# A change to a kernel

A Trainium2 kernel in Tile for eight cores. Each change is traced through the code before it is run; then its result is given, and at the end why.

## The inputs

From the reference program:

~~~python
D_MODEL = 1024
BATCH = 1
SEQ = 512
DEPTH = 2
HEAD_DIM = 64
MIX_WIDTH = D_MODEL
FOURIER_WIDTH = MIX_WIDTH // 2
N_HEADS = (MIX_WIDTH - FOURIER_WIDTH) // HEAD_DIM
N_KV_HEADS = 2
KV_GROUP = N_HEADS // N_KV_HEADS
WINDOW = 128
BLOCK = 128
ROPE_THETA = 10000.0
D_FF = 2816
CONV_WIDTH = 3
EPS = 1e-6
Q_COLS = N_HEADS * HEAD_DIM
KV_COLS = N_KV_HEADS * HEAD_DIM
IN_COLS = FOURIER_WIDTH + Q_COLS + 2 * KV_COLS
kernel_name = "hybrid_fourier_swa_convffn_encoder"
_drawn_inputs = setup_float32
def setup_float32(seed: int = 0) -> dict:
    key = jax.random.key(0)
    ks = jax.random.split(key, 16)
    f32 = jnp.float32
    res_scale = (2.0 * DEPTH) ** -0.5
    def nrm(k, shape, scale):
        return jax.random.normal(k, shape, f32) * scale
    return {
        "x": nrm(ks[0], (BATCH, SEQ, D_MODEL), 1.0),
        "norm1": 1.0 + nrm(ks[1], (DEPTH, D_MODEL), 0.02),
        "w_in": nrm(ks[2], (DEPTH, D_MODEL, IN_COLS), D_MODEL ** -0.5),
        "w_fourier": nrm(ks[3], (DEPTH, FOURIER_WIDTH, FOURIER_WIDTH), FOURIER_WIDTH ** -0.5),
        "b_fourier": nrm(ks[4], (DEPTH, FOURIER_WIDTH), 0.02),
        "q_norm": 1.0 + nrm(ks[5], (DEPTH, HEAD_DIM), 0.02),
        "k_norm": 1.0 + nrm(ks[6], (DEPTH, HEAD_DIM), 0.02),
        "sink": nrm(ks[7], (DEPTH, N_HEADS), 0.5),
        "g_fourier_out": 1.0 + nrm(ks[8], (DEPTH, FOURIER_WIDTH), 0.02),
        "g_attn_out": 1.0 + nrm(ks[9], (DEPTH, Q_COLS), 0.02),
        "w_o": nrm(ks[10], (DEPTH, MIX_WIDTH, D_MODEL), MIX_WIDTH ** -0.5 * res_scale),
        "norm2": 1.0 + nrm(ks[11], (DEPTH, D_MODEL), 0.02),
        "w_up": nrm(ks[12], (DEPTH, D_MODEL, 2 * D_FF), D_MODEL ** -0.5),
        "conv_w": nrm(ks[13], (DEPTH, CONV_WIDTH, 2 * D_FF), CONV_WIDTH ** -0.5),
        "conv_b": nrm(ks[14], (DEPTH, 2 * D_FF), 0.02),
        "w_down": nrm(ks[15], (DEPTH, D_FF, D_MODEL), D_FF ** -0.5 * res_scale),
    }
def setup_float32(seed=0):
    import zlib
    import numpy as np
    out = dict(_drawn_inputs(seed))
    spreads = {}
    factors = {'norm1': 3.169,
     'b_fourier': 3.3,
     'q_norm': 6.724,
     'k_norm': 7.362,
     'sink': 8.0,
     'g_fourier_out': 6.714,
     'g_attn_out': 5.834,
     'norm2': 5.515,
     'conv_b': 5.217}
    for name, (base, spread) in spreads.items():
        noise = np.random.default_rng([zlib.crc32(name.encode()), seed]).standard_normal(out[name].shape)
        drawn = base * np.exp(spread * noise) if base else spread * noise
        out[name] = __import__('jax').numpy.asarray(drawn.astype(out[name].dtype))
    for name, factor in factors.items():
        out[name] = (out[name] * factor).astype(out[name].dtype)
    return out
def setup_inputs():
    return {k: jnp.asarray(v).astype(jnp.bfloat16) for k, v in setup_float32(0).items()}
~~~

## The kernel

This version passes the check below. Parts that the changes do not touch are left out, as marked.

~~~python
import numpy as np
import ml_dtypes
import concourse.bass as bass
from concourse import mybir
BF = mybir.dt.bfloat16
HF = mybir.dt.float16
F32 = mybir.dt.float32
I32 = mybir.dt.int32
ACTF = mybir.ActivationFunctionType
ALU = mybir.AluOpType
ALL = ("core_a", "core_b", "hbm")
GROUPS = [list(range(8))]
# ... lines 13 to 17 left out
def _consts():
# ... lines 19 to 21 left out
    gtok = np.array([[[_tok(r, 4 * p + g) for g in range(4)] for p in range(16)] for r in range(8)]).reshape(128, 4)
    idx = np.arange(n)
    ang = 2.0 * np.pi * ((idx[:, None] * idx[None, :]) % n) / n
    C = np.cos(ang) / np.sqrt(n)
    S = np.sin(ang) / np.sqrt(n)
    dft = np.stack([C, -S], 0).reshape(2, 4, 128, n).transpose(2, 0, 1, 3)
    seq = np.zeros((8, 128, 4, 2, 64), np.float32)
    for r in range(8):
        seq[r, :, :, 0, :] = C[gtok][:, :, own[r]]
        seq[r, :, :, 1, :] = S[gtok][:, :, own[r]]
    d = 64
    inv = 1.0 / (10000.0 ** (np.arange(0, d, 2, dtype=np.float32) / d))
    a = own[:, None, :].astype(np.float32) * inv[None, :, None]
    cos = np.cos(a)
    sin = np.sin(a)
    cos64 = np.concatenate([cos, cos], 1)
    sin64 = np.concatenate([-sin, sin], 1)
    rope = np.stack([np.concatenate([cos64, cos64], 1), np.concatenate([sin64, sin64], 1)], 2)
    natural = own.reshape(-1)
    maskT = np.where(np.abs(own[:, :, None] - natural[None, None, :]) <= 128, 0.0, NEG)
    perm = np.zeros((128, 128))
    for i in range(128):
        j = i + 32 if (i % 64) < 32 else i - 32
        perm[j, i] = 1.0
    blk = np.zeros((128, 128))
    blk[:64, :64] = 1.0 / 64
    blk[64:, 64:] = 1.0 / 64
    eye = np.eye(128)
    dup = np.zeros((128, 128))
    swp = np.zeros((128, 128))
    for i in range(128):
        dup[i % 64, i] = 1.0
        swp[(i % 64 + 32) % 64, i] = 1.0
    mats = np.stack([eye, perm, blk, dup, swp], 1)
    selw = np.zeros((128, 136), np.float32)
    bck = np.zeros((8, 4, 128), np.float32)
    for hh in range(2):
        selw[64 * hh:64 * hh + 64, 8 + hh] = 1.0 / 64
        for j in range(4):
            bck[2 * j + hh, j, 64 * hh:64 * hh + 64] = 1.0
    return {
        "dft": dft.reshape(128, -1).astype(bf),
        "seq": seq.reshape(8 * 128, 512).astype(bf),
        "rope": rope.reshape(8 * 128, 128).astype(np.float32),
        "maskT": maskT.reshape(8 * 64, 512).astype(np.float16),
        "mats": mats.reshape(128, -1).astype(bf),
        "selw": selw.astype(np.float16),
        "bck": bck.reshape(8, -1).astype(np.float16),
    }
def kernel(tc, ins, outs):
    nc = tc.nc
    K = {k: nc.inline_tensor(v, name="cst_" + k) for k, v in _consts().items()}
    out = outs[0]
    pid = nc.sync.partition_id()
    from contextlib import ExitStack
    with ExitStack() as st:
        cp = st.enter_context(tc.sbuf_pool(name="const", bufs=1))
        wp = st.enter_context(tc.sbuf_pool(name="wts", bufs=1))
        ap = st.enter_context(tc.sbuf_pool(name="act", bufs=1))
        tp = st.enter_context(tc.sbuf_pool(name="tmp", bufs=1))
        tq = st.enter_context(tc.sbuf_pool(name="tmp2", bufs=2))
        pools = {t: st.enter_context(tc.psum_pool(name="ps" + t, bufs=n)) for t, n in (("a", 2), ("t", 4), ("b", 1), ("s", 1))}
        def ct(shape, dt, name):
            return cp.tile(shape, dt, name=name)
        dma = nc.sync.dma_start
        mats = ct([128, 5, 128], BF, "mats")
        nc.scalar.dma_start(out=mats[:].rearrange("p a b -> p (a b)"), in_=K["mats"][:, :])
        eye, perm, blk64, dupm, swpm = [mats[:, i, :] for i in range(5)]
        cmat = ct([128, 4, 128], BF, "cmat")
        one1k, one512, one1, epsm = [cmat[:, i, :] for i in range(4)]
        hi = float(ml_dtypes.bfloat16(1e-6))
        for ap_, v in ((one1k, 1.0 / 1024), (epsm, 0.0), (epsm[0:1], hi), (epsm[32:33], 1e-6 - hi),
                       (one512, 1.0 / 512), (one1, 1.0)):
            nc.vector.memset(ap_, v)
        prow1 = ct([16, 128], BF, "prow1")
        nc.scalar.dma_start(out=prow1[:], in_=ins["norm1"][:, :].rearrange("l (k p) -> (l k) p", p=128))
        xr = ct([64, 1024], BF, "xr")
# ... lines 99 to 104 stand in the diff
        for l in range(2):
            W[l]["up"] = wp.tile([128, 8, 2, 352], BF, name=f"wup{l}")
            W[l]["dn"] = wp.tile([128, 3, 1024], BF, name=f"wdn{l}")
        def load_in(l, parts):
            wi = ins["w_in"][l].rearrange("(k p) c -> p k c", p=128)
            res = []
            for nm in parts:
                lo, n = {"kv": (1024, 256), "u": (0, 512), "q": (512, 512)}[nm]
                W[l][nm] = wp.tile([128, 8, n], BF, name="w" + nm)
                for c in range(0, n, 256 if nm == "u" else n):
                    d = 256 if nm == "u" else n
                    res.append(dma(out=W[l][nm][:, :, c:c + d], in_=wi[:, :, lo + c:lo + c + d]))
            return res
        bfp = [ct([128, 512], BF, f"bfp{l}") for l in range(2)]
        for l in range(2):
            nc.gpsimd.memset(bfp[l][:], 0.0)
        def load_f(l):
            W[l]["f"] = wp.tile([128, 4, 512], BF, name="wf")
            return [dma(out=W[l]["f"][:], in_=ins["w_fourier"][l].rearrange("(k p) c -> p k c", p=128)),
                    dma(out=bfp[l][0:1, :], in_=ins["b_fourier"][l:l + 1, :])]
        def load_o(l):
            W[l]["of"] = wp.tile([128, 4, 1024], BF, name="wof")
            W[l]["oa"] = wp.tile([128, 4, 1024], BF, name="woa")
            return [dma(out=W[l]["of"][:], in_=ins["w_o"][l, 0:512, :].rearrange("(k p) c -> p k c", p=128))] + [
                dma(out=W[l]["oa"][64 * hh:64 * hh + 64],
                    in_=ins["w_o"][l, 512 + 256 * hh:768 + 256 * hh, :].rearrange("(i d) c -> d i c", d=64))
                for hh in range(2)]
        def load_up(l, gvs=(0, 1)):
            wu_ = ins["w_up"][l].rearrange("(k p) f -> p k f", p=128)
            return [dma(out=W[l]["up"][:, :, gv, :], in_=wu_[:, :, bass.ds(pid * 352 + 2816 * gv, 352)]) for gv in gvs]
        def load_dn(l):
            wd_ = ins["w_down"][l]
            return [dma(out=W[l]["dn"][:, 0:2, :], in_=wd_[0:256, :].rearrange("(j p) c -> p j c", p=128)),
                    dma(out=W[l]["dn"][0:96, 2, :], in_=wd_[256:352, :])]
        load_in(0, ["kv"])
        prowq = ct([4, 64], BF, "prowq")
        dma(out=prowq[0:2, :], in_=ins["q_norm"][:, :])
# ... lines 142 to 148 stand in the diff
        nc.gpsimd.memset(bck[:], 0.0)
        dma(out=bck[0:8].rearrange("p a b -> p (a b)"), in_=K["bck"][:, :])
        seq = ct([128, 4, 128], BF, "seq")
        dma(out=seq[:].rearrange("p a b -> p (a b)"), in_=K["seq"][bass.ds(pid * 128, 128), :])
        kkt = ct([128, 2, 2, 512], HF, "kkt")
        kk = [[kkt[:, l, hh, :] for hh in range(2)] for l in range(2)]
        qq = ct([128, 2, 4, 64], HF, "qq")
        def load_mask(l):
            return [dma(out=kkt[o, l, hh, :], in_=K["maskT"][bass.ds(pid * 64, 64), :])
                    for hh, o in ((0, slice(64, 128)), (1, slice(0, 64)))]
        load_mask(0)
# ... lines 160 to 179 stand in the diff
        selb_eye = ct([128, 128], HF, "eyh")
        nc.gpsimd.tensor_copy(selb_eye[:], eye)
        for hh, o in ((0, slice(64, 128)), (1, slice(0, 64))):
            nc.gpsimd.tensor_scalar(qq[o, hh], eye[o, o].unsqueeze(1).to_broadcast([64, 4, 64]), -NEG, None, ALU.mult)
        def psum(shape, dt=F32, tag="a"):
            return pools[tag].tile(shape, dt, name="p" + tag, tag=tag)
        def warm(n, tag="t"):
            pw = psum([128, 512], F32, tag)
            for _ in range(n):
                nc.tensor.matmul(pw[:], eye, mats[:, 0:4, :], start=True, stop=True)
        def gate(d):
            tc.add_manual_dep(d.ins, cc.last_trigger.ins.name,
                              mybir.DependencyInfo(mybir.DependencyClass.Sync, mybir.DependencyReason.DATA),
                              reason="bulk load after the send")
        st.enter_context(tc.manual_schedule(engines={mybir.EngineType.PE, mybir.EngineType.Activation}))
        nc.scalar.activation(dum[:, 2:3], ones64[:, 0:1], ACTF.Sqrt)
        xT = ap.tile([128, 8, 64], F32, name="xT0")
        pn_ = psum([128, 16], BF, "s")
        nc.tensor.transpose(pn_[:], prow1[:], eye[0:16, 0:16])
        par1 = ct([128, 16], F32, "par1")
        nc.scalar.copy(par1[:], pn_[:])
        for e in range(2):
            pt = psum([128, 4, 64], BF)
            for k in range(4):
                nc.tensor.transpose(pt[:, k, :], xr[:, 512 * e + 128 * k:512 * e + 128 * k + 128], eye[0:64, 0:64])
            nc.vector.tensor_copy(xT[:, 4 * e:4 * e + 4], pt[:])
        sinkf = ct([128, 8], F32, "sinkf")
        nsink = ct([128, 8], F32, "nsink")
        par = ct([128, 128], F32, "par")
        cpar = ct([128, 6, 8], F32, "cpar")
        ctab = ct([128, 2, 2, 2, 64], F32, "ctab")
        def params_qk():
# ... lines 212 to 238 stand in the diff
                for j in range(3):
                    sz = 128 if j < 2 else 96
                    nc.tensor.transpose(pc_[0:sz, 3 * gv + j, :], crow[:, gv, 128 * j:128 * j + sz], eye[0:8, 0:8])
            cv_, pv_ = [t_[:].rearrange("p (g j) c -> p g j c", g=2) for t_ in (cpar, pc_)]
            nc.scalar.copy(cv_[:, :, 0:2], pv_[:, :, 0:2])
            nc.scalar.copy(cv_[0:96, :, 2], pv_[0:96, :, 2])
        def newton(pss, out_dt, name):
            v = tp.tile([128, 64], F32, name="nv_" + name)
            y = tp.tile([128, 64], F32, name="ny_" + name)
            z = tp.tile([128, 64], out_dt, name="nz_" + name)
            t = tp.tile([128, 64], F32, name="nt_" + name)
            V = nc.vector
            V.tensor_scalar(y[:].bitcast(I32), pss.bitcast(I32), -0.5, 1597463007.0, ALU.mult, ALU.add)
            for it in range(2):
                V.tensor_tensor(t[:], y[:], y[:], ALU.mult)
                V.scalar_tensor_tensor(t[:], t[:], -0.5, pss, ALU.mult, ALU.mult)
                V.scalar_tensor_tensor((z if it else y)[:], t[:], 1.5, y[:], ALU.add, ALU.mult)
            return z
        def root(pss, out_dt, name):
            rt = tp.tile([128, 64], F32, name="rt_" + name)
            nc.scalar.activation(rt[:], pss, ACTF.Sqrt)
            z = tp.tile([128, 64], out_dt, name="rz_" + name)
# ... lines 261 to 277 stand in the diff
            if after:
                after()
            h = ap.tile([128, nk, 64], HF, name=hname)
            hk = nk // 2
            for e in range(2):
                sl = slice(hk * e, hk * e + hk)
                nc.vector.tensor_tensor(h[:, sl], xg[:, sl], rs[:].unsqueeze(1).to_broadcast([128, hk, 64]), ALU.mult)
                if each:
                    each(e, h[:, sl])
            return h
        def dummy(f, col):
            nc.scalar.activation(dum[:, col:col + 1], ones64[:, 0:1], f)
        uvs = [ap.tile([64, 642], BF, name=f"uvs{l}") for l in range(2)]
        uvg = [ap.tile([128, 4, 642], BF, name=f"uvg{l}") for l in range(2)]
        ks = [ap.tile([128, 64], HF, name=f"ks{l}") for l in range(2)]
        hg = [ap.tile([128, 2, 8, 4, 64], HF, name=f"hg{l}") for l in range(2)]
        dp = [ap.tile([128, 8, 4, 64], BF, name=f"dp{e}") for e in range(2)]
        dg = [ap.tile([128, 2, 8, 256], BF, name=f"dg{l}") for l in range(2)]
        og = [dg[0][0:64].rearrange("p e r c -> p (e r c)"), hg[0][0:64].rearrange("p e r k c -> p (e r k c)").bitcast(BF)]
        og = [o.rearrange("p (r c) -> p r c", r=8) for o in og]
        shared = [t for l in range(2) for t in (uvg[l][:], kk[l][0][0:64], kk[l][1][64:128], hg[l][:], dg[l][:])]
        cc = st.enter_context(tc.collective(replica_groups=GROUPS, shared_outs=shared, sems=20))
        semi = iter(cc.sems)
        def bcast(dst, src, **kw):
            s = next(semi)
            inc = cc.remote_dma_broadcast_einops(dst, src, remote_sem=s, **kw)
            cc.wait_inc(s, inc, acquire=[dst])
        for l in range(2):
# ... lines 306 to 312 stand in the diff
                nc.scalar.activation(sq[:], psx[:], ACTF.Square)
                nc.scalar.copy(kb[:], psx[:])
                t1 = tp.tile([128, n, 64], F32, name=f"t1_{n}")
                t2 = tp.tile([128, n, 64], F32, name=f"t2_{n}")
                cb = [ctab[:, l, qi, cs, :].unsqueeze(1).to_broadcast([128, n, 64]) for cs in range(2)]
                nc.vector.tensor_tensor(t1[:], kb[:], cb[0], ALU.mult)
                def sums():
                    pss = psum([128, 64], F32, "s")
                    nc.tensor.matmul(pss[:], epsm, ones64[:], start=True, stop=False)
                    for i in range(n):
                        nc.tensor.matmul(pss[:], sumw(i), sq[:, i, :], start=False, stop=(i == n - 1))
                    prot = psum([128, n, 64], F32, "t")
                    nc.tensor.matmul(prot[:].rearrange("p a b -> p (a b)"), perm, kb[:].rearrange("p a b -> p (a b)"),
                                     start=True, stop=True)
                    nc.vector.tensor_tensor(t2[:], prot[:], cb[1], ALU.mult)
                    nc.vector.tensor_tensor(t1[:], t1[:], t2[:], ALU.add)
                    return pss
                return t1, sums
# ... lines 331 to 347 stand in the diff
            if l == 0:
                for d in load_rest():
                    gate(d)
            else:
                for d in load_o(1) + load_up(1, (1,)) + load_dn(1):
                    gate(d)
            for e in range(2):
                psu = psum([64, 256], F32, "t")
                for k in range(8):
# ... lines 357 to 394 stand in the diff
                pS = psum([128, 512])
# ... lines 396 to 409 stand in the diff
                for hh in range(2):
                    nc.tensor.matmul(t_[:, 256 * hh:256 * hh + 256],
# ... lines 412 to 417 stand in the diff
            scoresT(1)
            scores(2)
            neg_max(0)
            scoresT(2)
# ... lines 422 to 427 stand in the diff
                    for cs in range(2):
                        nc.tensor.matmul(psf[:, m, :], dft[m // 2][:, cs, c, 128 * (m % 2):128 * (m % 2) + 128],
# ... lines 430 to 453 stand in the diff
                for hh in range(2):
                    for p in range(2):
                        nc.tensor.matmul(pY[:, p, hh, :], PT[g][:, 256 * hh + 128 * p:256 * hh + 128 * p + 128],
                                         uvg[l][:, g, 512 + 65 * hh:577 + 65 * hh],
                                         start=(g == 0 and hh == 0 and p == 0),
                                         stop=(g == 3 and hh == 1 and p == 1))
            den = tp.tile([128, 2, 2], F32, name="den")
            nc.vector.tensor_tensor(den[:], pY[:, :, :, 64], es[:].rearrange("q (hh p) -> q p hh", p=2), ALU.add)
            nc.vector.reciprocal(den[:], den[:])
            yq = tp.tile([128, 2, 2, 64], HF, name="yq")
            nc.vector.tensor_tensor(yq[:], pY[:, :, :, 0:64], den[:].unsqueeze(3).to_broadcast([128, 2, 2, 64]), ALU.mult)
            yas = []
            for c in range(2):
                ya = psum([128, 4, 64], HF, "t")
                for p in range(2):
                    nc.tensor.transpose(ya[:, 2 * p:2 * p + 2, :].rearrange("p a b -> p (a b)"),
                                        yq[:, p].rearrange("q h d -> q (h d)"), selb_eye[:])
                yas.append(ya)
            yan = ap.tile([128, 4, 64], HF, name="yan")
            nc.vector.tensor_tensor(yan[:], yas[0][:], par[:, 40 + 4 * l:44 + 4 * l].unsqueeze(2).to_broadcast([128, 4, 64]),
                                    ALU.mult)
            sqa = tp.tile([128, 4, 64], BF, name="sq4")
            nc.scalar.activation(sqa[:], yas[1][:], ACTF.Square)
            pso = psum([128, 8, 64], F32, "b")
            for m in range(8):
                for c in range(4):
                    nc.tensor.matmul(pso[:, m, :], w["of"][:, c, 128 * m:128 * m + 128], yfn[:, c, :],
                                     start=(c == 0), stop=(c == 3))
                if m == 3:
                    pss = psum([128, 64], F32, "s")
                    nc.tensor.matmul(pss[:], epsm, ones64[:], start=True, stop=False)
                    for k in range(4):
                        nc.tensor.matmul(pss[:], one512, sqa[:, k, :], start=False, stop=(k == 3))
                    ra = root(pss[:], F32, "a")
            xf = ap.tile([128, 8, 64], F32, name="xf")
            nc.vector.tensor_tensor(xf[:], xT[:], pso[:], ALU.add)
            x2 = ap.tile([128, 8, 64], F32, name="x2")
            ta = tp.tile([128, 8, 64], F32, name="ta")
            for e in range(2):
                pso = psum([128, 4, 64], F32, "a")
                for m in range(4):
                    for c in range(4):
                        m0 = 512 * e + 128 * m
                        nc.tensor.matmul(pso[:, m, :], w["oa"][:, c, m0:m0 + 128], yan[:, c, :],
                                         start=(c == 0), stop=(c == 3))
                sl = slice(4 * e, 4 * e + 4)
                nc.vector.tensor_tensor(ta[:, sl], pso[:], ra[:].unsqueeze(1).to_broadcast([128, 4, 64]), ALU.mult)
# ... lines 501 to 513 stand in the diff
            def up(ti, e):
                j, gv = tiles[ti]
                sz = 128 if j < 2 else 96
                if e == 0:
                    pu[ti] = psum([128, 512], F32, "t")
                for k in range(4):
                    nc.tensor.matmul(pu[ti][0:sz, :], w["up"][:, 4 * e + k, gv, 128 * j:128 * j + sz], hv[:, e, k],
                                     start=(e == 0 and k == 0), stop=(e == 1 and k == 3))
            acts, cvs = [], {}
            def conv(ti):
                j, gv = tiles[ti]
                sz = 128 if j < 2 else 96
                p_ = pu[ti]
                cp_ = cpar[0:sz, 3 * gv + j, :]
                ctap = [cp_[:, 3 * l + t:3 * l + t + 1] for t in range(3)]
                t = tq.tile([128, 512], F32, name="cv%d" % gv)
                nc.scalar.activation(t[0:sz, :], p_[0:sz, :], ACTF.Identity, bias=cp_[:, 6 + l:7 + l], scale=ctap[1])
                nc.vector.scalar_tensor_tensor(t[0:sz, 1:512], p_[0:sz, 0:511], ctap[0],
                                               t[0:sz, 1:512], ALU.mult, ALU.add)
                nc.vector.scalar_tensor_tensor(t[0:sz, 0:511], p_[0:sz, 1:512], ctap[2],
                                               t[0:sz, 0:511], ALU.mult, ALU.add)
                if gv == 0:
                    cvs[j] = t
                else:
                    sg = tq.tile([128, 512], F32, name="sg")
                    nc.scalar.activation(sg[0:sz, :], cvs[j][0:sz, :], ACTF.Silu)
                    cvs[j] = sg
                    at = tp.tile([128, 512], BF, name=f"at{j}")
                    eng = nc.vector if j == 2 else nc.gpsimd
                    eng.tensor_tensor(at[0:sz, :], cvs[j][0:sz, :], t[0:sz, :], ALU.mult)
                    acts.append(at)
            for ti in range(3):
                up(ti, 0)
            for ti in range(3):
                up(ti, 1)
                conv(ti)
            for ti in range(3, 6):
                up(ti, 0)
                up(ti, 1)
                conv(ti)
            dummy(ACTF.Sqrt, 2)
            pds = {}
            def down(m, js):
                if js[0] == 0:
                    pds[m] = psum([128, 512], F32, "aabstttt"[m])
                for j in js:
                    sz = 128 if j < 2 else 96
                    nc.tensor.matmul(pds[m][:], w["dn"][0:sz, j, 128 * m:128 * m + 128], acts[j][0:sz, :],
                                     start=(j == 0), stop=(j == 2))
            def evac(m):
                dst = dp[m // 4][:].rearrange("p s m (h f) -> p m h s f", h=2)[:, m % 4]
                src = pds[m][:].rearrange("p (h s f) -> p h s f", h=2, s=8)
                if m % 2:
                    nc.vector.tensor_copy(dst, src)
                else:
                    nc.scalar.copy(dst, src)
            def a2a(e):
                bcast(dg[l][:, e], dp[e][:].rearrange("p s m f -> p s (m f)"), rearrange="R p S c -> S p R c")
            for m in range(7):
                down(m, (0, 1))
            for m in range(8):
                down(m, (2,) if m < 7 else (0, 1, 2))
                evac(m)
                if m == 3:
                    a2a(0)
            a2a(1)
            xT = ap.tile([128, 8, 64], F32 if l == 0 else BF, name=f"xT{l + 1}")
            for k0, k1 in ((0, 4), (4, 6), (6, 8)):
                e, n, c0 = k0 // 4, k1 - k0, 64 * (k0 % 4)
                px = psum([128, n, 64], F32, "a" if e else "b")
                for r in range(8):
                    nc.tensor.matmul(px[:].rearrange("p a b -> p (a b)"), eye, dg[l][:, e, r, c0:c0 + 64 * n],
                                     start=(r == 0), stop=(r == 7))
                sl = slice(k0, k1)
                nc.vector.tensor_tensor(xT[:, sl], x2[:, sl], px[:], ALU.add)
                if l == 0:
                    if e == 0:
                        warm(5)
                    continue
                po = psum([64, 128 * n], BF, "t")
                for k in range(n):
                    nc.tensor.transpose(po[:, 128 * k:128 * k + 128], xT[:, k0 + k, :], eye)
# ... lines 596 to 603 left out
~~~

## The check

Each version is built for the chip and then run in the instruction-level simulator with its race detector on. The run must end, and the outputs must be finite and agree with the reference within bounds. A version can fail by a data race, a semaphore race, a deadlock, NaN or inf, wrong values, a read of memory that it has not written, or a refusal by the build. The simulator fills memory that was never written with NaN and refuses most reads of bytes that still belong to an earlier tile. Tile gives a tile its slot at its first write; tiles of one tag take their slots in the order in which the code first writes them, while other ready work may be reordered; a deadlock over slots is found when the kernel is built.

## Change 1, to the kernel above

~~~diff
--- before.py
+++ after.py
@@ -99,6 +99,7 @@
         x2d = ins["x"][0]
         for h in range(2):
             dma(out=xr[32 * h:32 * h + 32, :], in_=x2d[bass.ds(pid * 32 + 256 * h, 32), :])
+        prow2 = ct([16, 128], BF, "prow2")
         prow = ct([128, 128], BF, "prow")
         nc.gpsimd.memset(prow[:], 0.0)
         W = [{}, {}]
@@ -142,7 +143,7 @@
         dma(out=prowq[2:4, :], in_=ins["k_norm"][:, :])
         rope = ct([128, 2, 64], F32, "rope")
         dma(out=rope[:].rearrange("p a b -> p (a b)"), in_=K["rope"][bass.ds(pid * 128, 128), :])
-        load_in(0, ["u", "q"])
+        load_in(0, ["q", "u"])
         selw = ct([128, 136], HF, "selw")
         dma(out=selw[:], in_=K["selw"][:, :])
         bck = ct([128, 4, 128], HF, "bck")
@@ -160,20 +161,22 @@
         sinkb = ct([128, 16], BF, "sinkb")
         sk = ins["sink"].tensor if hasattr(ins["sink"], "tensor") else ins["sink"]
         dma(out=sinkb[:], in_=bass.AP(tensor=sk, offset=0, ap=[[0, 128], [1, 16]]))
-        dma(out=prow[32:40, :], in_=ins["g_fourier_out"][:, :].rearrange("l (k p) -> (l k) p", p=128))
-        for l in range(2):
-            for hh in range(2):
-                dma(out=prow[40 + 4 * l:44 + 4 * l, 64 * hh:64 * hh + 64],
-                    in_=ins["g_attn_out"][l, 256 * hh:256 * hh + 256].rearrange("(i d) -> i d", d=64))
-        dma(out=prow[16:32, :], in_=ins["norm2"][:, :].rearrange("l (k p) -> (l k) p", p=128))
+        dft = [ct([128, 2, 4, 256], BF, f"dft{e}") for e in range(2)]
         crow = ct([8, 2, 352], BF, "crow")
-        dma(out=crow[0:6], in_=ins["conv_w"][:, :, :].rearrange("l t (g c) -> (l t) g c", g=2)[:, :, bass.ds(pid * 352, 352)])
-        dma(out=crow[6:8], in_=ins["conv_b"][:, :].rearrange("l (g c) -> l g c", g=2)[:, :, bass.ds(pid * 352, 352)])
-        dft = [ct([128, 2, 4, 256], BF, f"dft{e}") for e in range(2)]
         def load_rest():
             r = [dma(out=dft[e][:], in_=K["dft"][:, :].rearrange("p (a b c) -> p a b c", a=2, b=4)[:, :, :, 256 * e:256 * e + 256])
                  for e in range(2)]
-            return r + load_f(0) + load_o(0) + load_up(0) + load_dn(0)
+            r += load_f(0)
+            r.append(dma(out=prow[32:40, :], in_=ins["g_fourier_out"][:, :].rearrange("l (k p) -> (l k) p", p=128)))
+            for l in range(2):
+                for hh in range(2):
+                    r.append(dma(out=prow[40 + 4 * l:44 + 4 * l, 64 * hh:64 * hh + 64],
+                                 in_=ins["g_attn_out"][l, 256 * hh:256 * hh + 256].rearrange("(i d) -> i d", d=64)))
+            r += load_o(0)
+            r.append(dma(out=prow2[:], in_=ins["norm2"][:, :].rearrange("l (k p) -> (l k) p", p=128)))
+            r.append(dma(out=crow[0:6], in_=ins["conv_w"][:, :, :].rearrange("l t (g c) -> (l t) g c", g=2)[:, :, bass.ds(pid * 352, 352)]))
+            r.append(dma(out=crow[6:8], in_=ins["conv_b"][:, :].rearrange("l (g c) -> l g c", g=2)[:, :, bass.ds(pid * 352, 352)]))
+            return r + load_up(0) + load_dn(0)
         ones64 = ct([128, 64], BF, "ones64")
         nc.vector.memset(ones64[:], 1.0)
         dum = ct([128, 4], F32, "dum")
@@ -212,27 +215,33 @@
             parq = ct([64, 4], BF, "parq")
             pp_ = psum([64, 4], BF, "t")
             nc.tensor.transpose(pp_[:], prowq[:], eye[0:4, 0:4])
-            nc.scalar.copy(parq[:], pp_[:])
+            nc.vector.tensor_copy(parq[:], pp_[:])
             pq_ = psum([128, 2, 4], F32, "t")
             for a_ in range(2):
                 nc.tensor.matmul(pq_[:, a_, :], (dupm, swpm)[a_][0:64, :], parq[:], start=True, stop=True)
             gq = ct([128, 2, 4], F32, "gq")
-            nc.scalar.copy(gq[:], pq_[:])
+            nc.vector.tensor_copy(gq[:], pq_[:])
             for l in range(2):
-                for qi in range(2):
+                for qi in (1, 0):
                     for cs in range(2):
                         nc.gpsimd.tensor_scalar(ctab[:, l, qi, cs, :], rope[:, cs, :],
                                                 gq[:, cs, 2 * qi + l:2 * qi + l + 1],
                                                 0.125 if qi == 0 else 1.0, ALU.mult, ALU.mult)
-        def params_rest():
+        def params_sink():
             for i2 in range(2):
                 hs = slice(64 * i2, 64 * i2 + 64)
                 src = sinkb[hs].rearrange("p (c i) -> p i c", i=2)[:, i2]
-                nc.scalar.copy(sinkf[hs], src)
-                nc.scalar.mul(nsink[hs], src, -1.0)
+                nc.vector.tensor_copy(sinkf[hs], src)
+                nc.vector.tensor_scalar(nsink[hs], src, -1.0, None, ALU.mult)
+        def params_rest():
             pp_ = psum([128, 128], BF, "t")
             nc.tensor.transpose(pp_[:], prow[:], eye)
-            nc.scalar.copy(par[:], pp_[:])
+            nc.vector.tensor_copy(par[:], pp_[:])
+        par2 = ct([128, 16], F32, "par2")
+        def params_norm2():
+            pp_ = psum([128, 16], BF, "t")
+            nc.tensor.transpose(pp_[:], prow2[:], eye[0:16, 0:16])
+            nc.vector.tensor_copy(par2[:], pp_[:])
         def params_conv():
             pc_ = psum([128, 6, 8], BF, "t")
             for gv in range(2):
@@ -261,17 +270,26 @@
             with nc.allow_low_precision(reason="the factor is a matmul operand"):
                 nc.vector.reciprocal(z[:], rt[:])
             return z
-        def norm(src, nk, ones, g, hname, rs_fn=root, nwarm=0, after=None, each=None, parts=None):
+        def norm(src, nk, ones, g, hname, rs_fn=root, nwarm=0, after=None, each=None, parts=None, pre=None, dve=False):
             sq = tp.tile([128, nk, 64], BF, name="sq" + str(nk))
+            if dve:
+                yc = tp.tile([128, nk, 64], HF, name="yc")
+                nc.vector.tensor_copy(yc[:], src)
+                src = yc[:]
             xg = tp.tile([128, nk, 64], F32, name="xg" + str(nk))
             pss = psum([128, 64], F32, "s")
             nc.tensor.matmul(pss[:], epsm, ones64[:], start=True, stop=False)
             for k0, k1 in parts or ([(0, 4)] if nk == 4 else [(0, 4), (4, 8)]):
                 sl, hk = slice(k0, k1), k1 - k0
-                nc.scalar.activation(sq[:, sl], src[:, sl], ACTF.Square)
+                if dve:
+                    nc.vector.tensor_tensor(sq[:, sl], src[:, sl], src[:, sl], ALU.mult)
+                else:
+                    nc.scalar.activation(sq[:, sl], src[:, sl], ACTF.Square)
                 (nc.gpsimd if nk == 8 else nc.vector).tensor_tensor(xg[:, sl], src[:, sl], g[:, sl].unsqueeze(2).to_broadcast([128, hk, 64]), ALU.mult)
                 for k in range(k0, k1):
                     nc.tensor.matmul(pss[:], ones, sq[:, k, :], start=False, stop=(k == nk - 1))
+            if pre:
+                pre()
             if nwarm:
                 warm(nwarm)
             rs = rs_fn(pss[:], F32, "n")
@@ -306,7 +324,8 @@
             w = W[l]
             uv65 = uvs[l][:, 512:642].rearrange("t (h c) -> t h c", h=2)
             nc.gpsimd.memset(uv65[:, :, 64:65], 1.0)
-            h = norm(xT[:], 8, one1k, par1[:, 8 * l:8 * l + 8], "h1", nwarm=4, parts=[(0, 4), (4, 6), (6, 8)] if l else None)
+            h = norm(xT[:], 8, one1k, par1[:, 8 * l:8 * l + 8], "h1", nwarm=4, parts=[(0, 4), (4, 6), (6, 8)] if l else None,
+                     pre=None if l else params_qk)
             def rotate(psx, n, qi, sumw):
                 kb = tp.tile([128, n, 64], HF, name=f"kb{n}")
                 sq = tp.tile([128, n, 64], HF, name=f"sqk{n}")
@@ -331,17 +350,32 @@
             psk = psum([128, 1, 64])
             for k in range(8):
                 nc.tensor.matmul(psk[:, 0, :], w["kv"][:, k, 0:128], h[:, k, :], start=(k == 0), stop=(k == 7))
-            if l == 0:
-                params_qk()
             tk, ksums = rotate(psk, 1, 1, lambda i: blk64)
             psv = psum([64, 2, 64], F32, "b")
-            for k in range(8):
-                nc.tensor.matmul(psv[:].rearrange("t a b -> t (a b)"), h[:, k, :], w["kv"][:, k, 128:256],
-                                 start=(k == 0), stop=(k == 7))
-            pssk = ksums()
+            def v_proj():
+                for k in range(8):
+                    nc.tensor.matmul(psv[:].rearrange("t a b -> t (a b)"), h[:, k, :], w["kv"][:, k, 128:256],
+                                     start=(k == 0), stop=(k == 7))
+            if l == 0:
+                v_proj()
+            psq = psum([128, 4, 64])
+            for i in range(4):
+                if i == 2 * l:
+                    pssk = ksums()
+                    rk = root(pssk[:], F32, "k")
+                    nc.vector.tensor_tensor(ks[l][:], tk[:, 0, :], rk[:], ALU.mult)
+                for hh in range(2):
+                    c0 = 256 * hh + 64 * i
+                    for k in range(8):
+                        nc.tensor.matmul(psq[64 * hh:64 * hh + 64, i, :], w["q"][:, k, c0:c0 + 64],
+                                         h[:, k, :], start=(k == 0), stop=(k == 7))
+            tq_, qsums = rotate(psq, 4, 0, lambda i: selw[:, 8 - 2 * i:136 - 2 * i])
+            if l == 1:
+                v_proj()
+            pssq = qsums()
             nc.scalar.copy(uv65[:, :, 0:64], psv[:])
-            rk = root(pssk[:], F32, "k")
-            nc.vector.tensor_tensor(ks[l][:], tk[:, 0, :], rk[:], ALU.mult)
+            rq = root(pssq[:], HF, "q")
+            dummy(ACTF.Exp, 3)
             for hh in range(2):
                 hs = slice(64 * hh, 64 * hh + 64)
                 bcast(kk[l][hh][hs, :].rearrange("p (r f) -> p r f", r=8), ks[l][hs, :], repeat="R p f -> S p R f")
@@ -357,38 +391,17 @@
                     nc.tensor.matmul(psu[:], h[:, k, :], w["u"][:, k, 256 * e:256 * e + 256], start=(k == 0), stop=(k == 7))
                 if e == 0:
                     nc.scalar.copy(uvs[l][:, 0:256], psu[:])
+                    pbk = psum([128, 4, 64], F32, "t")
+                    for i in range(4):
+                        nc.tensor.matmul(pbk[:, i, :], bck[:, i, :], rq[:], start=True, stop=True)
+                    for hh in range(2):
+                        hs = slice(64 * hh, 64 * hh + 64)
+                        nc.vector.tensor_tensor(qq[hs, hh], tq_[hs], pbk[hs], ALU.mult)
                 else:
                     nc.vector.tensor_copy(uvs[l][:, 256:512], psu[:])
+                    warm(3, "a")
                 cs_ = slice(0, 256) if e == 0 else slice(256, 642)
                 bcast(uvg[l][:, :, cs_], uvs[l][:, cs_], repeat="R (p g) c -> S (R p) g c", sizes={"g": 4})
-            psq = psum([128, 4, 64])
-            for i in range(4):
-                for hh in range(2):
-                    c0 = 256 * hh + 64 * i
-                    for k in range(8):
-                        nc.tensor.matmul(psq[64 * hh:64 * hh + 64, i, :], w["q"][:, k, c0:c0 + 64],
-                                         h[:, k, :], start=(k == 0), stop=(k == 7))
-            tq_, qsums = rotate(psq, 4, 0, lambda i: selw[:, 8 - 2 * i:136 - 2 * i])
-            warm(3, "a")
-            pssq = qsums()
-            rq = root(pssq[:], HF, "q")
-            dummy(ACTF.Exp, 3)
-            warm(3, "a")
-            pbk = psum([128, 4, 64], F32, "t")
-            for i in range(4):
-                nc.tensor.matmul(pbk[:, i, :], bck[:, i, :], rq[:], start=True, stop=True)
-            for hh in range(2):
-                hs = slice(64 * hh, 64 * hh + 64)
-                nc.vector.tensor_tensor(qq[hs, hh], tq_[hs], pbk[hs], ALU.mult)
-            if l == 0:
-                params_rest()
-            psz = psum([128, 4, 128], F32, "b")
-            for c in range(4):
-                for g in range(4):
-                    nc.tensor.matmul(psz[:, c, :], uvg[l][:, g, 128 * c:128 * c + 128], seq[:, g, :],
-                                     start=(g == 0), stop=(g == 3))
-            zt = tp.tile([128, 4, 128], BF, name="zt")
-            nc.scalar.copy(zt[:], psz[:])
             mx = tp.tile([128, 4], F32, name="mx")
             def scores(ix):
                 hh, p = ix // 2, ix % 2
@@ -396,14 +409,15 @@
                 nc.tensor.matmul(pS[:], qq[:, hh, 2 * p:2 * p + 2, :], kk[l][hh], start=True, stop=True)
                 nc.vector.tensor_reduce(mx[:, ix:ix + 1], pS[:], mybir.AxisListType.X, ALU.max)
             mb = tp.tile([128, 4], BF, name="mb")
+            mf = tp.tile([128, 4], F32, name="mf")
             D = tp.tile([128, 4, 128], BF, name="D")
             es = tp.tile([128, 4], F32, name="es")
             def neg_max(hh):
                 cs_ = slice(2 * hh, 2 * hh + 2)
-                nc.vector.scalar_tensor_tensor(mb[:, cs_], mx[:, cs_], -1.0, nsink[:, 4 * l + 2 * hh:4 * l + 2 * hh + 2],
+                nc.vector.scalar_tensor_tensor(mf[:, cs_], mx[:, cs_], -1.0, nsink[:, 4 * l + 2 * hh:4 * l + 2 * hh + 2],
                                                ALU.mult, ALU.min)
-                nc.vector.tensor_tensor(D[:, cs_], eye.unsqueeze(1).to_broadcast([128, 2, 128]),
-                                        mb[:, cs_].unsqueeze(2).to_broadcast([128, 2, 128]), ALU.mult)
+                for ix in range(2 * hh, 2 * hh + 2):
+                    nc.scalar.activation(D[:, ix, :], eye, ACTF.Copy, scale=mf[:, ix:ix + 1])
             pT = []
             def scoresT(g):
                 t_ = psum([128, 512], F32, "t")
@@ -412,6 +426,8 @@
                                      kk[l][hh].rearrange("p (q g) -> p g q", g=4)[:, g],
                                      qq[:, hh].rearrange("p a b -> p (a b)"), start=(hh == 0), stop=False)
                 pT.append(t_)
+            if l == 0:
+                params_sink()
             scores(0)
             scores(1)
             scoresT(0)
@@ -422,6 +438,24 @@
             scoresT(3)
             scores(3)
             neg_max(1)
+            nc.vector.tensor_copy(mb[:], mf[:])
+            nc.vector.tensor_tensor(es[:], sinkf[:, 4 * l:4 * l + 4], mb[:], ALU.add)
+            nc.scalar.activation(es[:], es[:], ACTF.Exp)
+            psz = psum([128, 4, 128], F32, "b")
+            for c in range(4):
+                for g in range(4):
+                    nc.tensor.matmul(psz[:, c, :], uvg[l][:, g, 128 * c:128 * c + 128], seq[:, g, :],
+                                     start=(g == 0), stop=(g == 3))
+            zt = tp.tile([128, 4, 128], BF, name="zt")
+            nc.vector.tensor_copy(zt[:], psz[:])
+            PT = []
+            def exps(gs):
+                for g in gs:
+                    nc.tensor.matmul(pT[g][:], one1, D[:].rearrange("p a b -> p (a b)"), start=False, stop=True)
+                    P = tp.tile([128, 512], BF, name=f"PT{g}")
+                    nc.scalar.activation(P[:], pT[g][:], ACTF.Exp)
+                    PT.append(P)
+            exps(range(4))
             psf = psum([128, 4, 64], F32, "b")
             for m in range(4):
                 for c in range(4):
@@ -430,24 +464,16 @@
                                          zt[:, c, 64 * cs:64 * cs + 64], start=(c == 0 and cs == 0),
                                          stop=(c == 3 and cs == 1))
             fb = tp.tile([128, 4, 64], BF, name="fb")
-            nc.scalar.copy(fb[:], psf[:])
-            nc.vector.tensor_tensor(es[:], sinkf[:, 4 * l:4 * l + 4], mb[:], ALU.add)
-            nc.scalar.activation(es[:], es[:], ACTF.Exp)
-            PT = []
-            def exps(gs):
-                for g in gs:
-                    nc.tensor.matmul(pT[g][:], one1, D[:].rearrange("p a b -> p (a b)"), start=False, stop=True)
-                    P = tp.tile([128, 512], BF, name=f"PT{g}")
-                    nc.scalar.activation(P[:], pT[g][:], ACTF.Exp)
-                    PT.append(P)
-            exps(range(4))
+            nc.vector.tensor_copy(fb[:], psf[:])
+            if l == 0:
+                params_rest()
             psy = psum([128, 4, 64], F32, "b")
             for m in range(4):
                 nc.tensor.matmul(psy[:, m, :], bfp[l][:, 128 * m:128 * m + 128], ones64[:], start=True, stop=False)
                 for c in range(4):
                     nc.tensor.matmul(psy[:, m, :], w["f"][:, c, 128 * m:128 * m + 128], fb[:, c, :],
                                      start=False, stop=(c == 3))
-            yfn = norm(psy[:], 4, one512, par[:, 32 + 4 * l:36 + 4 * l], "yfn", rs_fn=newton,
+            yfn = norm(psy[:], 4, one512, par[:, 32 + 4 * l:36 + 4 * l], "yfn", rs_fn=newton, dve=True,
                        after=lambda: dummy(ACTF.Sqrt, 2))
             pY = psum([128, 2, 2, 65], F32, "a")
             for g in range(4):
@@ -501,13 +527,15 @@
                 nc.vector.tensor_tensor(x2[:, sl], xf[:, sl], ta[:, sl], ALU.add)
             def send(e, hs):
                 bcast(hg[l][:, e], hs, repeat="R p k f -> S p R k f")
-            norm(x2[:], 8, one1k, par[:, 16 + 8 * l:24 + 8 * l], "h2", nwarm=8, each=send,
+            if l == 0:
+                params_norm2()
+            norm(x2[:], 8, one1k, par2[:, 8 * l:8 * l + 8], "h2", nwarm=6, each=send,
                  after=lambda: dummy(ACTF.Silu, 0))
             if l == 0:
-                for d in load_in(1, ["kv", "u", "q"]) + load_mask(1) + load_f(1) + load_up(1, (0,)):
+                for d in load_in(1, ["kv", "q", "u"]) + load_mask(1) + load_f(1) + load_up(1, (0,)):
                     gate(d)
                 params_conv()
-            warm(8)
+            warm(4)
             hv = hg[l][:].rearrange("p e r k (h f) -> p e k h r f", h=2)
             tiles = [(j, gv) for j in range(3) for gv in range(2)]
             pu = {}
~~~

### Trace

1. The hunks in order.
- `prow2` [16,128] BF joins pool "const".
- `load_in(0, ["q", "u"])` swaps the order of two loads.
- `g_fourier_out`, `g_attn_out`, `norm2`, `conv_w` and `conv_b` move into `load_rest`, so they are gated. `norm2` now lands in `prow2`.
- `params_qk` copies on VectorE and fills ctab for k first. `params_rest` splits into `params_sink`, `params_rest` and `params_norm2` (`par2`, tag "t").
- `norm` gains `pre` and `dve` (new tile `yc`).
- `psq` (tag "a") moves ahead of the kk broadcasts, with `ksums` inside its loop. `v_proj` (tag "b") changes place by layer.
- `pbk` (tag "t") moves into the u loop, and `warm(3, "a")` moves too.
- `mf` is added, and D comes from ScalarE.
- psz, exps and psf are reordered, and several evacuations go to VectorE.
- h2 uses `par2`, warm counts shrink, and layer 1 loads kv, q, u.

2. Who writes the moved parameters? `prow` is zeroed on GpSimd, then rows 32:40 and 40:48 arrive by DMA. Rows 16:32 stay zero instead of holding norm2. Reads of `par` are columns 32+4l to 36+4l and 40+4l to 44+4l, so 32 to 47. No remaining printed read uses columns 16:32, because h2 takes `par2[:, 8 * l:8 * l + 8]`. The norm2 rearrangement gives row 8l+k, so layer 1 reads 8:16, and the transpose of [16,128] into [128,16] matches. The `params_rest` call now stands before `norm(psy...)`, ahead of the first `par` read; `params_norm2` stands ahead of h2. Each layout is right.

3. Can the gate close a cycle? `gate(d)` makes each load wait for the last kk trigger. That trigger needs `ks[0]`, hence `tk`, `rk`, `h` and `w["kv"]`, and ctab from `rope` and `prowq`. All those loads are written before `load_rest` and are not gated. `w["q"]` is also loaded in `load_in(0, ["q", "u"])`, ungated. `sinkb`, `selw`, `bck` and the mask are ungated too. First uses of gated data are `dft` in psf, then prow, of, prow2, crow. Those come after the kk sends, so no cycle arises.

4. Does `params_qk` inside `norm` run before its operands exist? It is called for l=0 only, after the sum matmuls. It takes two "t" banks, evacuated by `parq` and `gq` on VectorE. PSUM to SBUF on VectorE is legal, and neither copy waits on later PE work. The k column of `gq` is 2+l, matching rows 2:4 of `prowq`; ctab is traced before `rotate` reads it.

5. Projection order on PE, l=0: psk, psv, then ksums at i=0 (`2 * l`), q for i=0 to 3, qsums. At l=1: psk, q for i=0 and 1, ksums, q for 2 and 3, psv, qsums. ScalarE at l=1: Square and copy of psk, rk's Sqrt, Square and copy of psq, uv65 copy, rq's Sqrt. Each needs only PE work printed ahead of it. Tag "s" goes norm pss, pssk, pssq: rs and rk read the first two before pssq's matmuls must write. The single "b" bank for psv at l=1 was last the layer-0 px, freed by the xT addition.

6. Does ksums disturb open psq sums? Each (i, hh) group finishes k=7 before the next, and ksums falls between groups, writing an "s" and a "t" bank. psq sits in "a". The PSUM rule about `first_mm` clearing a bank applies per bank and quadrant, so no open sum is cleared.

7. Tag "a", two slots: psk 0, psq 1, warm 0, then four pS alternating, then pY. psq is read by ScalarE before qsums. The warm tile has no reader. The pS banks are released by the max reductions. No PE write needs a release that lies behind it.

8. Tag "t": prot k, prot q, psu0, pbk, psu1, then four pT. psu0 is freed by the ScalarE copy, pbk by the two qq products, psu1 by a VectorE copy. The new risk is `params_rest`, which needs a "t" slot while all four are pT. The transpose follows `exps(range(4))`; each Exp needs only its matmul and D, so a slot comes free.

9. D on ScalarE: `activation(D[:, ix, :], eye, ACTF.Copy, scale=mf[:, ix:ix + 1])`. ScalarE takes a [128,1] scale pointer; mf is fp32. `neg_max(0)` waits on scores 0 and 1, and `neg_max(1)` on 2 and 3, all earlier on PE than exps. The diagonal is mf rounded to bf16 on output, and `mb` is the same rounding by `tensor_copy`, so `es` and P use the same shift. mf columns 0:2 and 2:4 are both written before the whole `mb` copy. `params_sink` precedes both users and fills both halves, 8 columns each.

10. Tag "b": psv, psz, psf, psy, pso. Evacuations are uv65, zt, fb and yc, each traced before the next tile. psz reads uvg after both broadcasts' waits. Could the e=1 broadcast send 256:642 without v? The uv65 copy is now after pssq but still before the u loop, and Tile sees its write of uvs.

11. `dve=True`: yc is HF, written from psy, then squared with matching start partitions; the product goes to bf16. psy values are of the order of a few, far inside fp16. Tag sq4 is shared with `sqa` as earlier in the kernel; sqa's write comes after this norm's sum matmuls, so no slot cycle.

12. Semaphores: per layer two for kk, two for uvg, two for hg and two for dg, 16 of 20 before the closing output lines. Their order is unchanged. qq's layer-1 write follows layer-0 score reads by tracked dependencies.

13. Space, bytes per partition: weights 75,776; constants about 28,264; act 66,344; tmp about 24,264; tmp2 12,288. The sum is about 206,936 against about 212,800, with the closing output lines unseen; a bf16 [64,1024] row there would add 2,048. Growth is 256+64+512+16 = 848. About 4,000 remain under that assumption.

14. No fault was reached. The riskiest new access is the `params_rest` slot under four live pT tiles, closed by `nc.scalar.activation(P[:], pT[g][:], ACTF.Exp)` ahead of it. Residual doubts are space and the builder's handling of a pointer scale with Copy. The forecast is a pass.

Verdict before the run: it passes the check (chance of passing: 88 in 100).

### Result

The version passed the check.

## Why change 1 passed

A near version read memory that it had not written, or went out of bounds:

~~~text
concourse.bass_interp.WorkerFailure: Worker process crashed during simulation: 2 (exit code 1), 3 (exit code 1), 6 (exit code 1), 7 (exit code 1), 8 (exit code 1)
Worker 2 raised RuntimeError: Attempt to read data for sbuf tensor nsink_204 (id: 38) accessed memory that's uninitialized
(The other workers' errors are in this exception's `raised`, and on stderr.)
~~~

From that version to this one:

~~~diff
--- before.py
+++ after.py
@@ -228,5 +228,5 @@
                                                 gq[:, cs, 2 * qi + l:2 * qi + l + 1],
                                                 0.125 if qi == 0 else 1.0, ALU.mult, ALU.mult)
-        def params_rest():
+        def params_sink():
             for i2 in range(2):
                 hs = slice(64 * i2, 64 * i2 + 64)
@@ -234,4 +234,5 @@
                 nc.vector.tensor_copy(sinkf[hs], src)
                 nc.vector.tensor_scalar(nsink[hs], src, -1.0, None, ALU.mult)
+        def params_rest():
             pp_ = psum([128, 128], BF, "t")
             nc.tensor.transpose(pp_[:], prow[:], eye)
@@ -426,4 +427,6 @@
                                      qq[:, hh].rearrange("p a b -> p (a b)"), start=(hh == 0), stop=False)
                 pT.append(t_)
+            if l == 0:
+                params_sink()
             scores(0)
             scores(1)
@@ -525,5 +528,7 @@
             def send(e, hs):
                 bcast(hg[l][:, e], hs, repeat="R p k f -> S p R k f")
-            norm(x2[:], 8, one1k, par2[:, 8 * l:8 * l + 8], "h2", nwarm=6, each=send, pre=None if l else params_norm2,
+            if l == 0:
+                params_norm2()
+            norm(x2[:], 8, one1k, par2[:, 8 * l:8 * l + 8], "h2", nwarm=6, each=send,
                  after=lambda: dummy(ACTF.Silu, 0))
             if l == 0:
~~~

The easiest place to break was the order in which code writes the small parameter tiles and first reads them. `neg_max(0)` reads `nsink[:, 4 * l + 2 * hh:4 * l + 2 * hh + 2]`. In this version `if l == 0: params_sink()` stands just before `scores(0)`, so both 64-partition halves of `nsink` and `sinkf` are written before `neg_max` and before `es` reads `sinkf`.

In the near version those writes sat at the top of `params_rest`, whose call comes after `exps(range(4))`. `neg_max` was therefore traced first, there was no earlier write to depend on, and the run stopped with `nsink_204` "uninitialized". The message names the tensor; the read is that of `neg_max` at `l = 0`, since no other printed line reads `nsink` and the lines left out stand either before its `ct` call or after the call of `params_rest`.

The rule comes from the code and the message: a dependency is drawn only to accesses already traced.

The same diff moves `params_norm2` from `pre=` to a call ahead of `norm`. Inside `norm`, the `xg` product reads `g`, here `par2`, before `if pre: pre()` runs, so the near version had a second unwritten read there (not run: the first error ended it). `params_qk` may stay in `pre`, because `ctab` is first read later, in `rotate`.

On a chip. No chip run of this version is shown, and a pass in the simulator leaves that open.

The trace in hindsight. The forecast was right. Step 2 decided it for `par` and `par2` ("`params_norm2` stands ahead of h2"), and step 9 for the sink tiles ("`params_sink` precedes both users and fills both halves, 8 columns each").

Step 14 ranked the `params_rest` slot as riskiest; the near version's message shows that the placement of `params_sink` was the tighter point, and its code shows the same fault for `params_norm2`; in this version both are closed.

Step 12 is true in "16 of 20 before the closing output lines": eight broadcasts per layer over two layers make 16, which agrees with its own per-layer list.

Step 13 rested partly on closing lines that are left out. The pass settles the doubts about space and a pointer scale with `ACTF.Copy`, for the build and simulator.

To carry over. When parameter set-up is moved into a later helper or a callback inside another function, check for each tile that the call is traced before its first reader, including readers inside that function ahead of the callback.
